# Row-tiled low-order score matmuls for the latent attention units, with a shared shifted copy of the queries

A Trainium2 kernel in Tile, reviewed for correctness before it was run.

## The reference

~~~python
import jax, jax.numpy as jnp
from jax import lax
import numpy as np
D_MODEL = 2048
BATCH = 1
SEQ = 256
DEPTH = 2
GRID_W = 64
CTX_LEN = 256
N_BRANCH = 4
BRANCH_W = 512
HEAD_DIM = 64
NA_HEADS = BRANCH_W // HEAD_DIM
NA_WIN_ROWS = 8
NA_WIN_COLS = 16
POOL_SIZES = (2, 4, 8, 16)
POOL_GROUP = BRANCH_W // len(POOL_SIZES)
GQA_Q_HEADS = BRANCH_W // HEAD_DIM
GQA_KV_HEADS = 2
Q_BLOCK = 128
ROPE_THETA = 10000.0
CONV_WIDTH = 31
EPS = 1e-6
PROJ_PARTS = (
    ("a_k", BRANCH_W), ("a_v", BRANCH_W),
    ("c_k", GQA_KV_HEADS * HEAD_DIM), ("c_v", GQA_KV_HEADS * HEAD_DIM),
    ("a_q", BRANCH_W), ("c_q", BRANCH_W),
    ("a_gate", BRANCH_W), ("b_in", BRANCH_W), ("b_gate", BRANCH_W),
    ("c_gate", BRANCH_W), ("d_glu", 2 * BRANCH_W), ("d_gate", BRANCH_W),
    ("merge", N_BRANCH * D_MODEL),
)
KV_COLS = 2 * BRANCH_W + 2 * GQA_KV_HEADS * HEAD_DIM
IN_COLS = sum(w for _, w in PROJ_PARTS)
kernel_name = "hybrid_parallel_gated_diffusion_block"
def split_proj(p):
    out = {}
    off = 0
    for name, w in PROJ_PARTS:
        if off + w > p.shape[-1]:
            break
        out[name] = p[..., off:off + w]
        off += w
    return out
def rms_norm(x, g):
    xf = x.astype(jnp.float32)
    y = xf * lax.rsqrt(jnp.mean(xf * xf, axis=-1, keepdims=True) + EPS)
    return (y * g).astype(x.dtype)
def layer_norm(x, g, b):
    xf = x.astype(jnp.float32)
    mu = jnp.mean(xf, axis=-1, keepdims=True)
    var = jnp.mean(jnp.square(xf - mu), axis=-1, keepdims=True)
    return ((xf - mu) * lax.rsqrt(var + EPS) * g + b).astype(x.dtype)
def modulate(x, g, shift, scale):
    return rms_norm(x, g) * (1 + scale) + shift
def _rope_axis(x, pos):
    half = x.shape[-1] // 2
    freqs = ROPE_THETA ** (-jnp.arange(half, dtype=jnp.float32) / half)
    ang = pos.astype(jnp.float32)[:, None] * freqs[None, :]
    cos = jnp.cos(ang)[:, None, :]
    sin = jnp.sin(ang)[:, None, :]
    xf = x.astype(jnp.float32)
    x1, x2 = xf[..., :half], xf[..., half:]
    return jnp.concatenate([x1 * cos - x2 * sin, x2 * cos + x1 * sin], axis=-1).astype(x.dtype)
def rope_2d(x, rows, cols):
    a = x.shape[-1] // 2
    return jnp.concatenate([_rope_axis(x[..., :a], rows), _rope_axis(x[..., a:], cols)], axis=-1)
def neighbourhood_attention(q, k, v, k_ctx, v_ctx, rpb):
    B, S, H, hd = q.shape
    R = S // GRID_W
    wr = min(NA_WIN_ROWS, R)
    r = jnp.arange(R)
    row_start = jnp.clip(r - wr // 2, 0, R - wr)
    band_rows = row_start[:, None] + jnp.arange(wr)[None, :]
    cq = jnp.arange(GRID_W)
    col_start = jnp.clip(cq - NA_WIN_COLS // 2, 0, GRID_W - NA_WIN_COLS)
    kc = jnp.arange(GRID_W)
    col_ok = (kc[None, :] >= col_start[:, None]) & (kc[None, :] < col_start[:, None] + NA_WIN_COLS)
    row_off = band_rows - r[:, None] + (NA_WIN_ROWS - 1)
    col_off = jnp.clip(kc[None, :] - cq[:, None], -(NA_WIN_COLS - 1), NA_WIN_COLS - 1) + (NA_WIN_COLS - 1)
    bias = rpb[:, row_off[:, None, :, None], col_off[None, :, None, :]].astype(jnp.float32)
    bias = jnp.where(col_ok[None, None, :, None, :], bias, -jnp.inf)
    scale = hd ** -0.5
    qg = q.reshape(B, R, GRID_W, H, hd)
    kg = k.reshape(B, R, GRID_W, H, hd)[:, band_rows]
    vg = v.reshape(B, R, GRID_W, H, hd)[:, band_rows]
    s_band = jnp.einsum('brqhd,brjkhd->bhrqjk', qg, kg).astype(jnp.float32) * scale + bias[None]
    s_ctx = jnp.einsum('brqhd,bchd->bhrqc', qg, k_ctx).astype(jnp.float32) * scale
    nb = wr * GRID_W
    s = jnp.concatenate([s_band.reshape(B, H, R, GRID_W, nb), s_ctx], axis=-1)
    p = jax.nn.softmax(s, axis=-1).astype(v.dtype)
    p_band = p[..., :nb].reshape(B, H, R, GRID_W, wr, GRID_W)
    p_ctx = p[..., nb:]
    o = jnp.einsum('bhrqjk,brjkhd->brqhd', p_band, vg) + jnp.einsum('bhrqc,bchd->brqhd', p_ctx, v_ctx)
    return o.reshape(B, S, H, hd)
def dense_attention(q, k, v):
    B, L, Hq, hd = q.shape
    Hk = k.shape[2]
    qg = q.reshape(B, L, Hk, Hq // Hk, hd)
    s = jnp.einsum('bqkgd,bnkd->bkgqn', qg, k).astype(jnp.float32) * (hd ** -0.5)
    p = jax.nn.softmax(s, axis=-1).astype(v.dtype)
    return jnp.einsum('bkgqn,bnkd->bqkgd', p, v).reshape(B, L, Hq, hd)
def gqa_latent_attention(q, k, v, k_ctx, v_ctx):
    B, S, Hq, hd = q.shape
    k_all = jnp.concatenate([k, k_ctx], axis=1)
    v_all = jnp.concatenate([v, v_ctx], axis=1)
    nblk = S // Q_BLOCK
    qb = jnp.moveaxis(q.reshape(B, nblk, Q_BLOCK, Hq, hd), 1, 0)
    o = lax.map(lambda qi: dense_attention(qi, k_all, v_all), qb)
    return jnp.moveaxis(o, 0, 1).reshape(B, S, Hq, hd)
def multiscale_pool(u, w_pool, pool_scale):
    B, L, W = u.shape
    uf = u.astype(jnp.float32)
    csum = jnp.concatenate([jnp.zeros((B, 1, W), jnp.float32), jnp.cumsum(uf, axis=1)], axis=1)
    t = jnp.arange(L)
    outs = []
    for gi, ksz in enumerate(POOL_SIZES):
        sl = slice(gi * POOL_GROUP, (gi + 1) * POOL_GROUP)
        lo = jnp.clip(t - ksz // 2, 0, L - 1)
        hi = jnp.clip(t + ksz - 1 - ksz // 2, 0, L - 1)
        cg = csum[..., sl]
        mean = (cg[:, hi + 1] - cg[:, lo]) / (hi - lo + 1).astype(jnp.float32)[None, :, None]
        d = (mean - uf[..., sl]).astype(u.dtype)
        outs.append(d @ w_pool[gi])
    return jnp.concatenate(outs, axis=-1) * pool_scale
def conformer_conv(glu_in, conv_w, conv_b, ln_g, ln_b, w_pw):
    a, g = jnp.split(glu_in, 2, axis=-1)
    u = a * jax.nn.sigmoid(g)
    y = lax.conv_general_dilated(
        u, conv_w[:, None, :].astype(u.dtype), window_strides=(1,),
        padding=((CONV_WIDTH // 2, CONV_WIDTH // 2),),
        dimension_numbers=('NWC', 'WIO', 'NWC'), feature_group_count=BRANCH_W) + conv_b
    y = jax.nn.silu(layer_norm(y, ln_g, ln_b))
    return y @ w_pw
def branch_merge(p, o_a, o_b, o_c, o_d, w_branch, w_out):
    outs = (o_a * jax.nn.silu(p['a_gate']), o_b * jax.nn.silu(p['b_gate']),
            o_c * jax.nn.silu(p['c_gate']), o_d * jax.nn.silu(p['d_gate']))
    gates = jax.nn.sigmoid(p['merge'])
    y = 0
    for bi in range(N_BRANCH):
        y = y + gates[..., bi * D_MODEL:(bi + 1) * D_MODEL] * (outs[bi] @ w_branch[bi])
    return y @ w_out
def setup_inputs(seed: int = 0) -> dict:
    key = jax.random.key(seed)
    ks = jax.random.split(key, 24)
    f = jnp.float32
    nrm = lambda k, shape, s: jax.random.normal(k, shape, f) * s
    return {
        "x": nrm(ks[0], (BATCH, SEQ, D_MODEL), 1.0),
        "c": nrm(ks[1], (BATCH, D_MODEL), 1.0),
        "ctx": nrm(ks[2], (BATCH, CTX_LEN, D_MODEL), 1.0),
        "c_ctx": nrm(ks[3], (D_MODEL,), 1.0),
        "w_ada": nrm(ks[4], (DEPTH, D_MODEL, 3 * D_MODEL), D_MODEL ** -0.5),
        "b_ada": nrm(ks[5], (DEPTH, 3 * D_MODEL), 0.01),
        "g_pre": 1.0 + nrm(ks[6], (DEPTH, D_MODEL), 0.05),
        "g_post": 1.0 + nrm(ks[7], (DEPTH, D_MODEL), 0.05),
        "w_in": nrm(ks[8], (DEPTH, D_MODEL, IN_COLS), D_MODEL ** -0.5),
        "na_rpb": nrm(ks[9], (DEPTH, NA_HEADS, 2 * NA_WIN_ROWS - 1, 2 * NA_WIN_COLS - 1), 0.1),
        "pool_w": nrm(ks[10], (DEPTH, len(POOL_SIZES), POOL_GROUP, POOL_GROUP), POOL_GROUP ** -0.5),
        "pool_scale": 1.0 + nrm(ks[11], (DEPTH, BRANCH_W), 0.1),
        "q_norm": 1.0 + nrm(ks[12], (DEPTH, HEAD_DIM), 0.05),
        "k_norm": 1.0 + nrm(ks[13], (DEPTH, HEAD_DIM), 0.05),
        "conv_w": nrm(ks[14], (DEPTH, CONV_WIDTH, BRANCH_W), CONV_WIDTH ** -0.5),
        "conv_b": nrm(ks[15], (DEPTH, BRANCH_W), 0.01),
        "conv_ln_g": 1.0 + nrm(ks[16], (DEPTH, BRANCH_W), 0.05),
        "conv_ln_b": nrm(ks[17], (DEPTH, BRANCH_W), 0.01),
        "conv_pw": nrm(ks[18], (DEPTH, BRANCH_W, BRANCH_W), BRANCH_W ** -0.5),
        "w_branch": nrm(ks[19], (DEPTH, N_BRANCH, BRANCH_W, D_MODEL), BRANCH_W ** -0.5),
        "w_out": nrm(ks[20], (DEPTH, D_MODEL, D_MODEL), D_MODEL ** -0.5),
    }
def reference(x, c, ctx, c_ctx, w_ada, b_ada, g_pre, g_post, w_in, na_rpb, pool_w, pool_scale,
              q_norm, k_norm, conv_w, conv_b, conv_ln_g, conv_ln_b, conv_pw, w_branch, w_out):
    B, S, _ = x.shape
    Cn = ctx.shape[1]
    t = jnp.arange(S)
    rows = t // GRID_W
    cols = t % GRID_W
    hd = HEAD_DIM
    for l in range(DEPTH):
        last = l == DEPTH - 1
        shift, scale, gate = jnp.split(jax.nn.silu(c) @ w_ada[l] + b_ada[l], 3, axis=-1)
        shift_c, scale_c, gate_c = jnp.split(jax.nn.silu(c_ctx) @ w_ada[l] + b_ada[l], 3, axis=-1)
        h = modulate(x, g_pre[l], shift[:, None], scale[:, None])
        hc = modulate(ctx, g_pre[l], shift_c, scale_c)
        p = split_proj(h @ w_in[l])
        pc = split_proj(hc @ (w_in[l, :, :KV_COLS] if last else w_in[l]))
        ka_c = pc['a_k'].reshape(B, Cn, NA_HEADS, hd)
        va_c = pc['a_v'].reshape(B, Cn, NA_HEADS, hd)
        kc_c = rms_norm(pc['c_k'].reshape(B, Cn, GQA_KV_HEADS, hd), k_norm[l])
        vc_c = pc['c_v'].reshape(B, Cn, GQA_KV_HEADS, hd)
        o_a = neighbourhood_attention(p['a_q'].reshape(B, S, NA_HEADS, hd), p['a_k'].reshape(B, S, NA_HEADS, hd),
                                      p['a_v'].reshape(B, S, NA_HEADS, hd), ka_c, va_c, na_rpb[l])
        o_b = multiscale_pool(p['b_in'], pool_w[l], pool_scale[l])
        qc = rope_2d(rms_norm(p['c_q'].reshape(B, S, GQA_Q_HEADS, hd), q_norm[l]), rows, cols)
        kc = rope_2d(rms_norm(p['c_k'].reshape(B, S, GQA_KV_HEADS, hd), k_norm[l]), rows, cols)
        vc = p['c_v'].reshape(B, S, GQA_KV_HEADS, hd)
        o_c = gqa_latent_attention(qc, kc, vc, kc_c, vc_c)
        o_d = conformer_conv(p['d_glu'], conv_w[l], conv_b[l], conv_ln_g[l], conv_ln_b[l], conv_pw[l])
        y = branch_merge(p, o_a.reshape(B, S, BRANCH_W), o_b, o_c.reshape(B, S, BRANCH_W), o_d,
                         w_branch[l], w_out[l])
        x_next = x + gate[:, None] * rms_norm(y, g_post[l])
        if not last:
            o_a_c = dense_attention(pc['a_q'].reshape(B, Cn, NA_HEADS, hd), ka_c, va_c)
            o_b_c = multiscale_pool(pc['b_in'], pool_w[l], pool_scale[l])
            qc_c = rms_norm(pc['c_q'].reshape(B, Cn, GQA_Q_HEADS, hd), q_norm[l])
            o_c_c = dense_attention(qc_c, kc_c, vc_c)
            o_d_c = conformer_conv(pc['d_glu'], conv_w[l], conv_b[l], conv_ln_g[l], conv_ln_b[l], conv_pw[l])
            y_c = branch_merge(pc, o_a_c.reshape(B, Cn, BRANCH_W), o_b_c, o_c_c.reshape(B, Cn, BRANCH_W),
                               o_d_c, w_branch[l], w_out[l])
            ctx = ctx + gate_c * rms_norm(y_c, g_post[l])
        x = x_next
    return x
_drawn_inputs = setup_inputs
def setup_inputs(seed=0):
    import zlib
    import numpy as np
    out = dict(_drawn_inputs(seed))
    spreads = {}
    factors = {'b_ada': 3.121,
     'na_rpb': 8.0,
     'q_norm': 8.0,
     'k_norm': 8.0,
     'conv_b': 8.0,
     'conv_ln_g': 2.957,
     'conv_ln_b': 8.0}
    for name, (base, spread) in spreads.items():
        noise = np.random.default_rng([zlib.crc32(name.encode()), seed]).standard_normal(out[name].shape)
        drawn = base * np.exp(spread * noise) if base else spread * noise
        out[name] = __import__('jax').numpy.asarray(drawn.astype(out[name].dtype))
    for name, factor in factors.items():
        out[name] = (out[name] * factor).astype(out[name].dtype)
    return out
~~~

## The kernel before

This version passed the check below.

Parts that the change does not touch are left out, as marked.

~~~python
from contextlib import ExitStack
from collections import deque
import numpy as np
import concourse.bass as bass
import concourse.tile as tile
from concourse import mybir
from concourse._compat import with_exitstack
F32 = mybir.dt.float32
F32R = mybir.dt.float32r
AF = mybir.ActivationFunctionType
ALU = mybir.AluOpType
AX = mybir.AxisListType
D = 2048
NK = 16
EPS = 1e-6
TAPS = 31
POOLS = (2, 4, 8, 16)
PARTS = (("a_k", 512), ("a_v", 512), ("c_k", 128), ("c_v", 128), ("a_q", 512), ("c_q", 512),
         ("a_gate", 512), ("b_in", 512), ("b_gate", 512), ("c_gate", 512), ("d_glu", 1024),
         ("d_gate", 512), ("merge", 8192))
OFF = {}
_o = 0
# ... lines 23 to 25 left out
KO = ([("b_in", i) for i in range(4)] + [("a_k", i) for i in range(3)],
      [("b_in", i) for i in range(4)] + [("b_gate", i) for i in range(4)])
GLU = [("d_glu", i + 4 * s) for i in range(4) for s in range(2)]
# ... lines 29 to 33 left out
PROJ = ([("a_k", 3)] + _seq("a_q", "a_v", "b_gate", "c_k", "c_v", "c_q", "a_gate", "c_gate",
                                       "d_glu"),
        _seq("d_glu", "a_q", "c_q", "a_k", "a_v", "c_k", "c_v", "a_gate", "c_gate"))
LATE = _seq("d_gate")
ADA_AT = ("a_gate", "c_gate", "d_glu")
CONV_AT = ((2, 2), (0, 12))
MORDER = ((1, 0, 2, 3), (1, 3, 0, 2))
BR = "abcd"
CST = {}
# ... lines 43 to 47 left out
NCST = _o
class Step:
    __slots__ = ("unit", "half", "mm", "post", "pre", "pulls", "again", "cap")
    def __init__(self, unit, half, mm, post=None, pre=None, pulls=("", ""), again=False, cap=1.9):
        self.unit, self.half, self.mm, self.post, self.pre = unit, half, mm, post, pre
        self.pulls, self.again, self.cap = pulls, again, cap
class Unit:
    def __init__(self, src, widths, raw="raw", split="w", keep=False):
        self.src, self.widths, self.keep = src, widths, keep
        self.rpool, self.spool = raw, split
# ... lines 58 to 60 left out
class Kernel:
    NU = 73
    NRAW = 3
    NHI, NLO, LOOK = 4, 3, 3
    SLOW = 12
    KEPT = 14
    EARLY = (6, 14)
    def __init__(self, ctx, tc, a, out):
# ... lines 69 to 71 left out
        pool = lambda n, b, **k: ctx.enter_context(tc.tile_pool(name=n, bufs=b, **k))
        self.cp = pool("const", 1)
        self.rp = pool("raw", self.NRAW)
        self.hp = pool("whi", self.NHI)
# ... lines 76 to 89 left out
    def u(self, p="u", dt=F32):
        return self.up.tile([128, 512], dt, name=self.nm(p), tag="u")
# ... lines 92 to 99 left out
    def ps(self, p="p"):
        return self.pp.tile([128, 512], F32, name=self.nm(p), tag="b")
    def sm(self, n):
        return self.sp.tile([128, 64], F32, name=self.nm("sm"), tag="sm")[:, 0:n]
    def const(self, name, w, dt=F32):
        return self.cp.tile([128, w], dt, name=name)
# ... lines 106 to 111 left out
    def spend(self, w):
        c = w * 0.00105 + 0.2
        self.spent += c
        if self.spent + c > self.cap:
            self.spent = 0
            return True
        return False
    def split(self, hi, lo, src, lag=False):
        self.S.copy(hi, src)
        sub = lambda: self.V.tensor_tensor(lo, src, hi.bitcast(F32), ALU.subtract)
        self.defer(sub) if lag else sub()
    def mm3(self, out, wh, wl, xh, xl, first, last):
        mm = self.T.matmul
        mm(out, wh, xh, start=first, stop=False)
        mm(out, wh, xl, start=False, stop=False)
        mm(out, wl, xh, start=False, stop=last)
    def cst(self, l, name, i=0, n=1):
        o, _ = CST[name]
        return self.cs[:, l * NCST + o + i:l * NCST + o + i + n]
    def rstd(self, src, n, inv):
        V = self.V
# ... lines 133 to 151 left out
    def add(self, unit, half, mm, **k):
        if unit not in self.units[-2:]:
            self.units.append(unit)
        self.prog.append(Step(unit, half, mm, **k))
    def later(self, d, fn):
        self.later_q.append([self.j + d, fn])
    def pull(self, q):
        i = 0
        while i < len(q):
# ... lines 161 to 165 left out
            i += 1
            if not light:
                break
        return i > 0
    def need(self, fn, what):
        n = 0
        if not fn():
            self.flush()
        while not fn():
            assert self.pull(self.side) or self.pull(self.back), what
            self.flush()
# ... lines 177 to 179 left out
    def raw_dma(self, i):
        x = self.units[i]
        n = sum(x.widths)
        x.raw = self.u("raw") if x.rpool == "u" else self.rp.tile([128, 2048], F32, name=self.nm("raw"), tag="raw")
        self.nc.sync.dma_start(x.raw[:, 0:n], x.src)
    def run(self):
# ... lines 186 to 196 left out
        def ahead(i, n):
            if i >= len(prog) or i > self.j + (self.LOOK if self.j > self.SLOW else 1) or prog[i].unit.raw is None:
                return False
            if prog[i].again or prog[i].unit.spool == "u":
                return True
            return len({(id(p.unit), p.half) for p in prog[self.j:i + 1] if p.unit.spool == "w"}) <= n
        def piece(i, pool, n, dt_op):
            x, h = prog[i].unit, prog[i].half
            w, o = x.widths[h], sum(x.widths[:h])
            if x.spool == "w":
                t = [pool.tile([128, 1024], F32R, name=self.nm(n), tag=n)[:, 0:w]]
            else:
                t = [self.u(n, F32R)[:, 0:512] for _ in range(w // 512)]
            w //= len(t)
            for k, d in enumerate(t):
                dt_op(d, x.raw[:, o + k * w:o + (k + 1) * w], k)
            return t
        def hi_op(i):
            x, h = prog[i].unit, prog[i].half
            if prog[i].again:
                return
            x.hi[h] = piece(i, self.hp, "wh", lambda d, r, k: self.S.copy(d, r))
        def lo_op(i):
            nonlocal busy
            x, h = prog[i].unit, prog[i].half
            if prog[i].again:
                return
            x.lo[h] = piece(i, self.lp, "wl", lambda d, r, k: self.V.tensor_tensor(
                d, r, x.hi[h][k].bitcast(F32), ALU.subtract))
            left[id(x)] -= 1
            if not left[id(x)]:
                busy -= x.rpool != "u"
                dmas()
        self.setup()
        for self.j, st in enumerate(prog):
            self.flush()
            while ahead(nl, self.NLO) or nl <= self.j:
                while nh <= nl or (nh == nl + 1 and ahead(nh, self.NHI)):
                    hi_op(nh)
                    nh += 1
                lo_op(nl)
                nl += 1
            for fn in post:
                fn()
            post = []
            due = [f for f in self.later_q if f[0] <= self.j]
            self.later_q = [f for f in self.later_q if f[0] > self.j]
            for _, fn in due:
                fn()
            if st.pre:
                st.pre()
            hi, lo = st.unit.hi[st.half], st.unit.lo[st.half]
            if st.again or not st.unit.keep:
                del st.unit.hi[st.half], st.unit.lo[st.half]
            if st.unit.spool == "w":
                hi, lo = hi[0], lo[0]
            self.cap = st.cap
            for part in range(2):
                if part:
                    self.flush()
                for c in st.pulls[part]:
                    self.pull(self.side if c == "s" else self.back)
                st.mm(hi, lo, part)
            if st.post:
                post.append(st.post)
        self.flush()
        for fn in post:
            fn()
        self.flush()
        return self.log
    def setup(self):
        nc, a, V, S = self.nc, self.a, self.V, self.S
        self.cs = self.const("cs", 2 * NCST)
        self.ct = self.const("ct", 32)
        self.ident = self.const("ident", 128)
        self.onesr = self.const("onesr", 128, F32R)
        self.ones = self.const("ones", 128)
        self.perm = self.const("perm", 128)
        self.hsum = self.const("hsum", 50, F32R)
        self.row1 = self.const("row1", 32, F32R)
        self.sx = self.const("sx", 8)
        self.ab = [self.const(f"ab{l}", 64) for l in range(2)]
        self.gg = [self.const(f"gg{l}", 32) for l in range(2)]
        self.sc = self.const("sc", 32)
        self.sc4 = self.const("sc4", 64, F32R)
        self.hlf = self.const("hlf", 2 * (4 * TAPS + 8))
        nc.sync.dma_start(self.ct, a["cT"])
        self.x = []
        for k in range(NK):
            t = self.u("x")
            nc.sync.dma_start(t, a["xT"][k])
            self.x.append(t)
        for i, n in enumerate(("ident", "cst", "perm")):
            nc.sync.dma_start(self.cs if n == "cst" else getattr(self, n), a[n])
            self.raw_dma(i)
        hsum = self.u("heads")
        nc.sync.dma_start(hsum[:, 0:96], a["hsum"])
        V.memset(self.ones, 1.0)
        th = self.sm(32)
        S.activation(th, self.ct, AF.Tanh, scale=0.5)
        V.scalar_tensor_tensor(self.sc, th, 1.0, self.ct, ALU.add, ALU.mult)
        V.tensor_scalar(self.sc, self.sc, 0.5, None, ALU.mult)
        s4 = self.sc4.rearrange("p (n h) -> p n h", h=2)
        V.tensor_copy(s4[:, :, 0], self.sc)
        V.tensor_tensor(s4[:, :, 1], self.sc, s4[:, :, 0].bitcast(F32), ALU.subtract)
        sq = None
        for k in range(NK):
            t = self.u("sq")
            S.activation(t, self.x[k], AF.Square)
            if k:
                V.tensor_tensor(sq, sq, t, ALU.add)
            else:
                sq = t
        st = {}
        def sums():
            p = st["p"] = self.ps()
            self.tok_sums(sq, 512, p)
        def rstd():
            V.tensor_copy(self.sx, st["p"][:, 0:8])
            st["r"] = self.rstd(self.sx, 8, 1.0 / D)
        def bcast():
            p = st["p"] = self.ps()
            self.tok_bcast(st["r"], 512, p)
        def copy():
            self.R = self.u("R")
            S.copy(self.R, st.pop("p"))
        self.j = 0
        for i, fn in zip((0, 2, 4, 5), (sums, rstd, bcast, copy)):
            self.later(i, fn)
        V.tensor_copy(self.onesr, self.ones)
        self.later(4, lambda: self.setup_consts(hsum))
    def setup_consts(self, hsum):
        V = self.V
        V.tensor_copy(self.hsum, hsum[:, 0:50])
        V.tensor_copy(self.row1, hsum[:, 64:96])
        for l in range(2):
            V.tensor_scalar(self.cst(l, "b_scale", 0, 16), self.cst(l, "b_scale", 0, 16), 1.0, None, ALU.add)
            V.tensor_scalar(self.hlf[:, l * 132:l * 132 + 124], self.cst(l, "conv_w", 0, 124), 0.5, None, ALU.mult)
            V.tensor_scalar(self.hlf[:, l * 132 + 124:l * 132 + 132], self.cst(l, "ln_g", 0, 8), 0.5, None, ALU.mult)
    def mod_cols(self, l, k, scale, shift):
        ab = self.ab[l].rearrange("p (k c s) -> p k c s", c=2, s=2)
        self.V.tensor_scalar(ab[:, k, 0, :], scale, self.cst(l, "b_scale", k), self.cst(l, "g_pre", k),
                             ALU.add, ALU.mult)
        self.V.tensor_scalar(ab[:, k, 1, :], shift, self.cst(l, "b_shift", k), None, ALU.add)
    def modulate(self, l, k, s, out, xn):
        ab = self.ab[l].rearrange("p (k c s) -> p k c s", c=2, s=2)
        self.S.activation(out, xn, AF.Identity, scale=ab[:, k, 0, s:s + 1], bias=ab[:, k, 1, s:s + 1])
    def startup(self):
        V, S, T = self.V, self.S, self.T
        self.hh, self.hl = [None] * NK, [None] * NK
        def build(k):
            xn = self.x[k]
            for s in range(2):
                self.modulate(0, k, s, xn[:, s * 256:(s + 1) * 256], xn[:, s * 256:(s + 1) * 256])
            hi, lo = self.u("hh", F32R), self.u("hl", F32R)
            self.split(hi, lo, xn, lag=True)
# ... lines 353 to 355 left out
        def ada(g, q, half):
            def mm(hi, lo, i):
# ... lines 358 to 360 left out
                w = self.sc4[:, 4 * rb:4 * rb + 4]
                T.matmul(pa[g][0:4, :], w, hi[i], start=rb == 0, stop=False)
                T.matmul(pa[g][0:4, :], w, lo[i], start=False, stop=rb == 15)
            return mm
        def ada_post(g):
            def post():
                row = self.u("row")
                S.copy(row[0:4, :], pa.pop(g)[0:4, :])
                def cols():
                    pc = self.ps()
                    for j in range(4):
                        T.matmul(pc[:, 4 * j:4 * j + 4], row[0:4, j * 128:(j + 1) * 128], self.ident[0:4, 0:4],
                                 is_transpose=True)
                    for i in range(2):
# ... lines 375 to 388 left out
        def kout(k, h):
            def mm(hi, lo, part):
                for c in (((0, 1), (2, 3)), ((4, 5), (6,)))[h][part]:
                    if k == 0:
                        pk[c] = self.ps("pk")
                    s = slice((c - 4 * h) * 128, (c - 4 * h + 1) * 128)
                    self.mm3(pk[c], hi[:, s], lo[:, s], self.hh[k][0], self.hl[k][0], k == 0, k == 15)
            return mm
# ... lines 397 to 419 left out
    def store(self, l, n, i, p):
        V, S = self.V, self.S
        L = self.L
        T = L["T"] if n not in ("a_k", "a_v", "c_k", "c_v") else 512
# ... lines 424 to 442 left out
        else:
            t = self.slot(n, i, T)
            S.copy(t, p)
            L[n, i] = t
    def slot(self, key, i, T, dt=F32):
        L = self.L
        if T == 512:
            return self.u(key, dt)[:, :]
        k = ("half", key, i // 2)
        if k not in L:
            L[k] = self.u(key, dt)
        return L[k][:, (i % 2) * 256:(i % 2) * 256 + 256]
    def try_gate(self, b, i):
        L = self.L
        if (b, i) in L["gate"] and (b, i) in L["outr"] and (b, i) not in L["done"]:
            t = L["gate"].pop((b, i))
            o = L["outr"][b, i]
# ... lines 460 to 464 left out
    def proj_mm(self, box, xh, xl, T, half, nk=8):
        def mm(hi, lo, part):
            if half == 0 and part == 0:
                box.append(self.ps("pm"))
            XH, XL = xh(), xl()
            for i in range(part * nk // 2, (part + 1) * nk // 2):
                k = half * nk + i
                s = slice(i * 128, (i + 1) * 128)
                o = 0
                n = len(XH[k])
                for e, (ph, pl) in enumerate(zip(XH[k], XL[k])):
                    w = ph.shape[-1]
                    wh, wl = (hi[:, s], lo[:, s]) if not isinstance(hi, list) else (
                        t[i // 4][:, i % 4 * 128:i % 4 * 128 + 128] for t in (hi, lo))
                    self.mm3(box[0][:, o:o + w], wh, wl, ph, pl, k == 0 and e == 0,
# ... lines 480 to 482 left out
    def pool_task(self, l):
        L, V, S, T = self.L, self.V, self.S, self.T
        W = L["T"]
# ... lines 486 to 499 left out
        def finish(g, acc):
# ... lines 501 to 504 left out
            def mm():
                d["p"] = self.ps()[:, 0:W]
                s = slice(g * 128, (g + 1) * 128)
                self.mm3(d["p"], ph[:, s], pl[:, s], d["h"], d["l"], True, True)
            def evac():
# ... lines 510 to 541 left out
    def conv_task(self, l):
        L, V, S, T = self.L, self.V, self.S, self.T
        W = L["T"]
# ... lines 545 to 580 left out
        p = self.ps()[:, 0:W]
        T.matmul(p, self.onesr, th, start=True, stop=False)
        T.matmul(p, self.onesr, tl, start=False, stop=True)
        yield
        for i in range(4):
# ... lines 586 to 622 left out
        L["conv"] = sh, sl
        self.hold = False
    def conv_pw(self, l):
        x = Unit(self.a["convpw"][l], [1024, 1024])
        def mm(half):
            def f(hi, lo, part):
                L = self.L
                W = L["T"]
                c = 2 * half + part
                if c == 0:
                    self.need(lambda: "conv" in L, "conv")
                sh, sl = L["conv"]
                p = L["cp", c] = self.ps()[:, 0:W]
                for k in range(4):
                    s = slice((part * 4 + k) * 128, (part * 4 + k + 1) * 128)
                    self.mm3(p, hi[:, s], lo[:, s], sh[k], sl[k], k == 0, k == 3)
            return f
        def post(half):
            def f():
                L = self.L
                for c in (2 * half, 2 * half + 1):
                    o = self.slot("od", c, L["T"])
                    self.S.activation(o, L.pop(("cp", c)), AF.Copy, scale=0.5)
                    self.out_ready("d", c, o)
                if half:
                    del L["conv"]
            return f
        for half in range(2):
            self.add(x, half, mm(half), post=post(half))
    def attn(self, units):
        n = len(units)
        at = lambda i: units[i] if 0 <= i < n else None
        units[0]["prep"][0]()
        yield
        units[0]["prep"][1]()
        yield
        for i in range(n + 3):
            x, y, z = at(i), at(i - 1), at(i - 2)
            if z:
                self.att_ev(z, 1)
            if x:
                self.att_s(x)
            nx = at(i + 1)
            nx = nx["prep"] if nx and nx["prep"] else None
            if nx:
                nx[0]()
            yield
            if z:
                self.att_pv(z)
            if y:
                self.att_tr(y, 0 if y["lat"] else 1)
            if x:
                self.att_soft(x)
            if nx:
                nx[1]()
            yield
            if z:
                self.att_out(z)
            if y and y["lat"]:
                self.att_ev(y, 0)
                self.att_tr(y, 1)
            if x:
                self.att_norm(x)
            yield
    def att_s(self, x):
        q, kd, kl = (x["pair"][n][x["row"] // 64] for n in ("q", "kd", "kl"))
        if x["lat"]:
            ss = [self.ps("s")[:, :] for _ in range(2)]
        else:
            p = self.ps("s")
            ss = [p[:, 0:256], p[:, 256:512]]
        q0, k0 = (0, 0) if x["lat"] else (256, 256)
        for t in range(2):
            c = slice(q0 + t * 128, q0 + (t + 1) * 128)
            self.T.matmul(ss[t], q[:, c], kd[:, k0:512], start=True, stop=False)
            self.T.matmul(ss[t], q[:, c], kl[:, k0:512], start=False, stop=True)
        x["ss"] = ss
    def stack(self, src, w):
        r = self.us(2, w, "qs", F32R)
        for h, t in enumerate(r):
            a, b = slice(64 * h, 64 * h + 64), slice(64 - 64 * h, 128 - 64 * h)
            self.S.copy(t[a], src[a])
            self.defer(lambda t=t, a=a, b=b: self.V.tensor_tensor(t[b], src[a], t[a].bitcast(F32), ALU.subtract))
        return r
    def double(self, src):
        kd, kl = [self.u("kd", F32R) for _ in range(2)], [self.u("kl", F32R) for _ in range(2)]
        for h in range(2):
            a, b = slice(64 * h, 64 * h + 64), slice(64 - 64 * h, 128 - 64 * h)
            for o in (a, b):
                self.S.copy(kd[h][o], src[a])
            def low(t=kd[h], a=a, b=b, d=kl[h]):
                for o in (a, b):
                    self.V.tensor_tensor(d[o], src[a], t[a].bitcast(F32), ALU.subtract)
            self.defer(low)
        return kd, kl
    def vstack(self, p3, h):
        t = self.u("vs", F32R)
        t3 = t.rearrange("p (t f) -> p t f", t=4)
        self.split(t3[:, :, 0:64], t3[:, :, 64:128], p3[:, :, h * 64:(h + 1) * 64], lag=True)
        return [t[:, k * 128:(k + 1) * 128] for k in range(4)]
    def att_soft(self, x):
        V, S = self.V, self.S
        ss = x.pop("ss")
        st = x["st"] = self.sm(8)
        b = x["pair"].get("bias") if x["lat"] else None
        P = x["P"] = self.us(2, 512 if x["lat"] else 256, "P")
        for t in range(2):
            if b:
                V.scalar_tensor_tensor(ss[t][:, 0:256], b[x["row"] // 64][:, t * 256:(t + 1) * 256], 8.0,
                                       ss[t][:, 0:256], ALU.mult, ALU.add)
            V.tensor_reduce(st[:, t:t + 1], ss[t], axis=AX.X, op=ALU.max)
            V.tensor_scalar(st[:, 2 + t:3 + t], st[:, t:t + 1], -0.125, None, ALU.mult)
            S.activation(P[t], ss[t], AF.Exp, scale=0.125, bias=st[:, 2 + t:3 + t], accum_out=st[:, 4 + t:5 + t])
    def att_norm(self, x):
        st, P = x.pop("st"), x["P"]
        self.V.reciprocal(st[:, 6:8], st[:, 4:6])
        for t in range(2):
            self.S.activation(P[t], P[t], AF.Copy, scale=st[:, 6 + t:7 + t])
    def att_tr(self, x, c):
        o = 256 * c if x["lat"] else 0
        p = x["pt", c] = self.ps("pt")
        for k in range(2):
            for t in range(2):
                self.T.matmul(p[:, k * 256 + t * 128:k * 256 + t * 128 + 128],
                              x["P"][t][:, o + k * 128:o + (k + 1) * 128], self.ident, is_transpose=True)
        if c:
            del x["P"]
    def att_ev(self, x, c):
        x["th", c], x["tl", c] = self.u("th", F32R), self.u("tl", F32R)
        self.split(x["th", c], x["tl", c], x.pop(("pt", c)), lag=True)
    def att_pv(self, x):
        p = x["o"] = self.ps("o")[:, 0:256]
        vs = x["pair"]["vs"][x["row"] // 64]
        cs = (0, 1) if x["lat"] else (1,)
        for c in cs:
            for k in range(2):
                kt = 2 * c + k
                t = slice(k * 256, (k + 1) * 256)
                self.T.matmul(p, vs[kt], x["th", c][:, t], start=c == cs[0] and k == 0, stop=False)
                self.T.matmul(p, vs[kt], x["tl", c][:, t], start=False, stop=c == 1 and k == 1)
    def att_out(self, x):
        b, i = x["out"]
        p = x.pop("o")
        key = ("oatt", b, i)
        L = self.L
        if key not in L:
            L[key] = self.slot("o" + b, i, L["T"])
            L["cnt", b, i] = 0
        r = slice(x["row"], x["row"] + 64)
        o = 0 if x["lat"] else 256
        t = self.us(1, 256, "oo")[0]
        self.S.copy(t[0:64, :], p[64:128, :])
        def add():
            self.V.tensor_tensor(L[key][r, o:o + 256], p[0:64, :], t[0:64, :], ALU.add)
            L["cnt", b, i] += 1
            if L["cnt", b, i] == 2 * L["T"] // 256:
                self.out_ready(b, i, L.pop(key))
        self.defer(add)
    def load_bias(self, l, h):
# ... lines 782 to 784 left out
    def units_a(self, l):
        L = self.L
        W = L["T"]
        r = []
        for p in range(4):
            pair = {}
            def prep(p=p, pair=pair):
                pair["bias"] = [self.load_bias(l, 2 * p + h) for h in range(2)]
                pair["q"] = self.stack(L.pop(("a_q", p)), W)
                pair["kd"], pair["kl"] = self.double(L.pop(("a_k", p)))
                pair["vs"] = [[v[(2 * p + h) // 4][:, (2 * p + h) % 4 * 128:(2 * p + h) % 4 * 128 + 128]
                               for v in L["a_v"]] for h in range(2)]
                if p == 3:
                    del L["a_v"]
            f = (prep, lambda: None)
            for h in range(2):
                for lat in ([True, False] if W == 512 else [True]):
                    r.append(dict(pair=pair, row=64 * h, lat=lat, out=("a", p), prep=f))
                    f = None
        return r
    def tok_major(self, v):
        p = self.ps("vt")
        for t in range(4):
            s = slice(t * 128, (t + 1) * 128)
            self.T.matmul(p[:, s], v[:, s], self.ident, is_transpose=True)
        return p
    def attn_a(self, l):
        yield from self.attn(self.units_a(l))
    def attn_c(self, l):
        L, V, S, T = self.L, self.V, self.S, self.T
        W = L["T"]
# ... lines 816 to 822 left out
        gs = [self.cst(l, "k_norm")] + [self.cst(l, "q_norm")] * 4
        ss = self.ps("ss")
        sq = {}
        def square(i):
# ... lines 827 to 830 left out
        def sums(i):
            for e, t in enumerate(sq.pop(i)):
                T.matmul(ss[0:10, 0:wd[i]], self.hsum[:, 10 * i:10 * i + 10], t, start=i == 0 and e == 0,
                         stop=i == 4 and e == 1)
        for todo in ((0, 1), (2, 3), (4,), ()):
# ... lines 836 to 843 left out
        v, q, r, h = v[0:10, :], q[0:10, :], r[0:10, :], h[0:10, :]
        V.tensor_scalar(v, ss[0:10, :], 1.0 / 64, EPS, ALU.mult, ALU.add)
        S.activation(q, v, AF.Sqrt)
        yield
        for i in range(2):
            S.copy(hexp[i][0:10, 0:384], he[i][0:10, 0:384])
        V.reciprocal(r, q)
        V.tensor_tensor(h, r, r, ALU.mult)
# ... lines 852 to 862 left out
        def expand(i):
            p = pe[i] = self.ps("pe")[:, 0:wd[i]]
            e = hexp[i // 3][0:10, (i % 3) * 128:(i % 3 + 1) * 128]
            T.matmul(p, e, rh[:, 0:wd[i]], start=True, stop=False)
            T.matmul(p, e, rl[:, 0:wd[i]], start=False, stop=True)
        def norm(i):
            V.scalar_tensor_tensor(src[i], src[i], gs[i], pe.pop(i), ALU.mult, ALU.mult)
# ... lines 870 to 879 left out
        for i in range(10):
# ... lines 881 to 883 left out
            if i == 6:
                kd, kl = self.double(src[0])
            if i == 8:
                vt = self.tok_major(L.pop(("c_v", 0)))
# ... lines 888 to 892 left out
        for q in range(4):
            g = q // 2
            pair = dict(kd=[kd[g]] * 2, kl=[kl[g]] * 2, vs=[vv[g]] * 2)
            def prep(q=q, pair=pair):
                pair["q"] = self.stack(src[q], W)
                src[q] = None
            f = (prep, lambda: None)
            for h in range(2):
                for lat in ([True, False] if W == 512 else [True]):
                    us.append(dict(pair=pair, row=64 * h, lat=lat, out=("c", q), prep=f))
                    f = None
        yield from self.attn(us)
    def ada_task(self, kind):
        V, T = self.V, self.T
# ... lines 907 to 933 left out
        for g in range(n):
# ... lines 935 to 954 left out
            fin += finish(g, accs)
            self.busy = False
            if g == n - 1 or self.hold:
                while fin:
                    yield
                    fin.popleft()()
        yield
        row = self.u("row")
        self.S.copy(row[0:16, :], rows[0:16, :])
        yield
        pc = self.ps()
        for j in range(4):
            T.matmul(pc[:, 16 * j:16 * j + 16], row[0:16, j * 128:(j + 1) * 128], self.ident[0:16, 0:16],
                     is_transpose=True)
        for g in range(n):
# ... lines 970 to 982 left out
    def layer_proj(self, l, parts):
        rate = self.rate
        for n, i in parts:
# ... lines 986 to 992 left out
            T = 512 if kv or l == 0 else 256
            if l == 1 and not kv:
                xh, xl = (lambda: [t[0:1] for t in self.hh]), (lambda: [t[0:1] for t in self.hl])
            else:
# ... lines 997 to 1005 left out
            for half in range(2):
                self.add(x, half, self.proj_mm(box, xh, xl, T, half), post=post if half else None,
                         pre=pre if l == 1 and (n, i) == ("a_k", 0) and half == 0 else None,
                         pulls=("s", "b") if l == 0 and n == "d_gate" else rate[l, "kv" if kv else "p"] if l or n not in
                         ADA_AT else ("s", "sb"),
                         cap=1.1 if l == 1 and not kv else 1.9)
    def values(self, l, g):
        x = Unit(self.a["wv"][4 * l + g], [1024, 1024])
        def mm(half):
            def f(hi, lo, part):
                L = self.L
                k = 4 * g + 2 * half + part
                if k == 0:
                    L["pv"] = [self.ps("pv") for _ in range(4)]
                w = slice(part * 512, part * 512 + 512)
                for t in range(4):
                    n = self.hh[k][0].shape[-1] // 128
                    c = slice(t % n * 128, t % n * 128 + 128)
                    self.mm3(L["pv"][t], self.hh[k][t // n][:, c], self.hl[k][t // n][:, c], hi[:, w], lo[:, w],
                             k == 0, k == NK - 1)
            return f
        def post():
            L = self.L
# ... lines 1029 to 1038 left out
    def layer_merge(self, l):
        T = 512 if l == 0 else 256
        V, S = self.V, self.S
# ... lines 1042 to 1044 left out
        for bi, b in enumerate(MORDER[l]):
# ... lines 1046 to 1048 left out
            def begin(b=b, o=o):
                L = self.L
# ... lines 1051 to 1059 left out
            def branch(f0, o=o, bp=bp):
                def mm(hi, lo, c):
                    p = self.ps("pb")[:, 0:T]
                    for k in range(4):
                        s = slice((c * 4 + k) * 128, (c * 4 + k + 1) * 128)
                        self.mm3(p, hi[:, s], lo[:, s], o["h"][k], o["l"][k], k == 0, k == 3)
                    bp[f0 + c] = p
# ... lines 1067 to 1096 left out
    def ysplit(self, l, k):
        T = 512 if l == 0 else 256
# ... lines 1099 to 1101 left out
    def layer_out(self, l):
        T = 512 if l == 0 else 256
        S = self.S
        zg = self.zg[l] = [[None] * (NK // 2) for _ in range(2)]
        def begin():
# ... lines 1107 to 1109 left out
            for k in range(NK):
                if self.y[l][k] is not None:
                    self.ysplit(l, k)
            self.need(lambda: f"g{l}" in self.ada_done, f"gate {l}")
# ... lines 1114 to 1117 left out
        def evac(f, box, streams):
# ... lines 1119 to 1123 left out
            n = 256 * len(streams)
            h = slice(f % 2 * 256, f % 2 * 256 + 256)
            sq = self.us(1, n, "sq")[0]
            S.activation(sq, p[:, 0:n], AF.Square)
# ... lines 1128 to 1150 left out
        def steps(x, f, streams, again):
# ... lines 1152 to 1154 left out
            else:
                c = slice(streams[0] * 256, streams[0] * 256 + 256)
                yh, yl = (lambda: [[t[:, c]] for t in self.yh]), (lambda: [[t[:, c]] for t in self.yl])
            for half in range(2):
# ... lines 1159 to 1163 left out
        for f in range(NK):
            keep = l == 0 and f >= self.KEPT
            x = Unit(self.a["wm"][self.wi], [1024, 1024], keep=keep, split="w" if f == NK - 1 or not keep else "u")
            self.wi += 1
            steps(x, f, [0] if keep else list(range(T // 256)), False)
            if keep:
                kept[f] = x
# ... lines 1171 to 1183 left out
    def tail0(self):
        V, S = self.V, self.S
# ... lines 1186 to 1246 left out
        def ctx_task():
# ... lines 1248 to 1255 left out
            R = self.u("R")[:, 0:256]
            p = self.ps()
            self.tok_bcast(r, 256, p)
            S.copy(R, p[:, 0:256])
            yield
            xs, sq = [], []
# ... lines 1262 to 1276 left out
            t = self.sm(4)
            S.copy(t, p[:, 4:8])
            V.tensor_tensor(t, t, p[:, 0:4], ALU.add)
            r = self.rstd(t, 4, 1.0 / D)
# ... lines 1281 to 1285 left out
            yield
            S.copy(R2, p[:, 0:256])
            yield
            for g in range(G + 1):
# ... lines 1290 to 1295 left out
            self.ctx_ready = True
        self.ctx_ready = self.lat_ready = False
        self.side.append(lat_task())
        self.ctx_task = ctx_task
    def start1(self):
        pk = {}
        def kout(k):
            def mm(hi, lo, part):
                for c in range(4 * part, 4 * part + 4):
                    if k == 0 and c % 2 == 0:
                        pk[c // 2] = self.ps("pk")
                    s = slice(c * 128, (c + 1) * 128)
                    o = pk[c // 2][:, (c % 2) * 256:(c % 2) * 256 + 256]
                    self.mm3(o, hi[:, s], lo[:, s], self.hh[k][0], self.hl[k][0], k == 0 and c % 2 == 0,
# ... lines 1310 to 1315 left out
        def pre(k):
            if k == 0:
                self.need(lambda: self.lat_ready, "lat 1")
                self.side.append(self.ctx_task())
            if k < 12:
# ... lines 1321 to 1326 left out
    def tail1(self):
        V = self.V
# ... lines 1329 to 1333 left out
        R = p[:, 0:256].unsqueeze(1).to_broadcast([128, 2, 256])
# ... lines 1335 to 1342 left out
    def build(self):
# ... lines 1344 to 1348 left out
        self.ada_done = set()
        self.hold = self.busy = False
        self.y, self.zg = {}, {}
        self.new_layer(0)
# ... lines 1353 to 1373 left out
def layout(inp):
# ... lines 1375 to 1381 left out
    for l in range(2):
        sh, sc, ga = np.split(inp["b_ada"][l], 3)
        cw = inp["conv_w"][l].reshape(TAPS, 4, 128).transpose(2, 1, 0).reshape(128, 4 * TAPS)
        cst += [_cols(sc), _cols(sh), _cols(ga), _cols(inp["g_pre"][l]), _cols(inp["g_post"][l]),
                _cols(inp["pool_scale"][l]), cw, _cols(inp["conv_b"][l]), _cols(inp["conv_ln_g"][l]),
                _cols(inp["conv_ln_b"][l]), np.tile(inp["q_norm"][l], 2)[:, None],
                np.tile(inp["k_norm"][l], 2)[:, None]]
    a["cst"] = np.concatenate(cst, 1)
    def ada_cols(l, cols):
        w = np.concatenate([w_ada[l][:, c:c + 128] for c in cols], 1)
        return w.reshape(NK, 128, 512)
    pair = lambda g: [D + 256 * g, 256 * g, D + 256 * g + 128, 256 * g + 128]
    gate = lambda g: [2 * D + 512 * g + 128 * i for i in range(4)]
    a["ada0"] = np.concatenate([ada_cols(0, pair(g)).reshape(4, 4, 128, 512).transpose(0, 2, 1, 3).reshape(4, 128, 2048)
                                for g in range(8)])
    a["adaD"] = np.stack([ada_cols(0, gate(g)) for g in range(4)] + [ada_cols(1, pair(g)) for g in range(8)]
                         + [ada_cols(1, gate(g)) for g in range(4)])
    col = lambda n, i: OFF[n] + 128 * i
# ... lines 1400 to 1453 left out
    for ksz in POOLS:
        lo = np.clip(t - ksz // 2, 0, 255)
        hi = np.clip(t + ksz - 1 - ksz // 2, 0, 255)
        inv.append(np.tile((f32(1) / (hi - lo + 1).astype(f32))[None, :], (128, 1)))
    a["invc"] = np.stack([np.concatenate(inv[0:2], 1), np.concatenate(inv[2:4], 1)])
    return {n: np.ascontiguousarray(v) for n, v in a.items()}
def kernel(**inputs):
    import concourse.bacc as bacc
    from concourse.bass_utils import run_bass_kernel_spmd
    arrays = layout({n: np.asarray(v) for n, v in inputs.items()})
    nc = bacc.Bacc("TRN2", target_bir_lowering=False, num_devices=1)
    args, feed = {}, {}
    for n, v in arrays.items():
        feed[f"in_{n}_dram"] = v
        args[n] = nc.dram_tensor(f"in_{n}_dram", v.shape, mybir.dt.from_np(v.dtype), kind="ExternalInput").ap()
    out = nc.dram_tensor("out_0_dram", (D, 256), F32, kind="ExternalOutput").ap()
# ... lines 1470 to 1474 left out
~~~

## The change

In a latent attention unit, the correction matmul against the low part of K used all 128 rows, although only the 64 rows holding the high part of Q carry a term worth keeping. The change runs that correction at K=64: query tile 0 uses its own row half, and query tile 1 uses a copy of its high part placed in the opposite half. `double` already puts the low part of K in both halves, so the two short matmuls fall in different row groups and different PSUM banks and can overlap in the array. The shifted queries live in one small constant tile that `stack` refills for each pair of heads; context units keep the old form.

~~~diff
--- before.py
+++ after.py
@@ -273,8 +273,9 @@
         self.ones = self.const("ones", 128)
         self.perm = self.const("perm", 128)
         self.hsum = self.const("hsum", 50, F32R)
         self.row1 = self.const("row1", 32, F32R)
+        self.qo = [self.const(f"qo{i}", 128, F32R) for i in range(1)]
         self.sx = self.const("sx", 8)
         self.ab = [self.const(f"ab{l}", 64) for l in range(2)]
         self.gg = [self.const(f"gg{l}", 32) for l in range(2)]
         self.sc = self.const("sc", 32)
@@ -694,17 +695,26 @@
         q0, k0 = (0, 0) if x["lat"] else (256, 256)
         for t in range(2):
             c = slice(q0 + t * 128, q0 + (t + 1) * 128)
             self.T.matmul(ss[t], q[:, c], kd[:, k0:512], start=True, stop=False)
-            self.T.matmul(ss[t], q[:, c], kl[:, k0:512], start=False, stop=True)
+            if not x["lat"]:
+                self.T.matmul(ss[t], q[:, c], kl[:, k0:512], start=False, stop=True)
+        if x["lat"]:
+            a = slice(x["row"], x["row"] + 64)
+            b = slice(64 - x["row"], 128 - x["row"])
+            self.T.matmul(ss[0], q[a, 0:128], kl[a, :], start=False, stop=True)
+            self.T.matmul(ss[1], x["pair"]["q"][2][b, 0:128], kl[b, :], start=False, stop=True)
         x["ss"] = ss
     def stack(self, src, w):
         r = self.us(2, w, "qs", F32R)
+        o = self.qo[0]
+        for h in range(2):
+            self.S.copy(o[64 - 64 * h:128 - 64 * h, 0:128], src[64 * h:64 * h + 64, 128:256])
         for h, t in enumerate(r):
             a, b = slice(64 * h, 64 * h + 64), slice(64 - 64 * h, 128 - 64 * h)
             self.S.copy(t[a], src[a])
             self.defer(lambda t=t, a=a, b=b: self.V.tensor_tensor(t[b], src[a], t[a].bitcast(F32), ALU.subtract))
-        return r
+        return r + [o]
     def double(self, src):
         kd, kl = [self.u("kd", F32R) for _ in range(2)], [self.u("kl", F32R) for _ in range(2)]
         for h in range(2):
             a, b = slice(64 * h, 64 * h + 64), slice(64 - 64 * h, 128 - 64 * h)
~~~

## The check

The check is the build for the chip, then a run in the instruction-level simulator with its race detector on. The run must end, and the outputs must be finite and agree with the reference within bounds. The ways it can end:

A. it passes
B. a data race: two accesses to the same memory (SBUF, PSUM or DRAM) that nothing orders, a PSUM bank conflict among them
C. a semaphore race: a wait that different increments can meet, or an increment or clear that is not ordered with a wait and can change what the wait sees
D. deadlock or hang: instructions wait on each other for ever, whether the build finds the cycle, the simulator stops, or the run times out
E. NaN or inf turns up in an output or on the way
F. wrong values: finite, but they differ from the reference by more than the check allows
G. a read of memory that was never written or still holds another tile's data, or an access out of bounds
H. the build refuses the kernel: no space, an operand or instruction that the hardware rules do not allow, or a check of the builder such as low-precision accumulation
I. the chip stops the program with an error

## The review, before the run

**Layout of the shifted copy.** `stack` writes `o[64 - 64 * h:128 - 64 * h, 0:128]` from `src[64 * h:64 * h + 64, 128:256]`.
- Head 0's second query tile goes to partitions 64..127, and head 1's goes to 0..63.
- `att_s` uses `b = slice(64 - x["row"], 128 - x["row"])`, which is 64..127 for row 0 and 0..63 for row 64. The two agree.
- Latent tokens are columns 0..255 (`q0 = 0`), so 128:256 is tile t=1. In layer 1 `src` is 256 wide, so the slice stays in bounds.
- The two copies cover all 128 partitions and all 128 columns of `qo`, so nothing unwritten is read.

**K operand.** `double` loops `for o in (a, b)` for `kl[h]`, so both halves hold the low part of the same head. For the grouped branch, `kl=[kl[g]] * 2` is doubled in the same way. Each new matmul has lhsT and rhs on the same 64 partitions, starting at 0 or 64, which are legal row-tile starts.

**PSUM.** A latent unit takes two full banks, `ss = [self.ps("s")[:, :] for _ in range(2)]`.
- Each bank gets one K=128 matmul with `start=True` and one K=64 matmul with `stop=True`. Both cover 128 output partitions by 512 columns, so every written bit is set before the accumulation.
- The Trainium skill's PSUM page warns against two row tiles writing one bank at once. Here they write different banks.
- A short matmul shares rows with the K=128 matmul into its own bank, and PE matmuls finish in program order.
- Interleaving open groups across banks is already done in `values`.

**Reuse of the single `qo[0]`.** This place deserves the least trust.
- Inside one generator, iteration i calls `att_s(x)` before `nx[0]()`. Only a pair's first unit carries a `prep`.
- With W=512 the units are h0 lat, h0 ctx, h1 lat, h1 ctx. The next refill is emitted after the fourth unit's scores, so both latent reads come first.
- With W=256 it is emitted after the second unit. Tile tracks the write after read between the PE read and the ScalarE copy.
- The remaining question is whether `attn_a` and `attn_c` can alternate, since both use the same tile. `pull` passes from an unfinished task to a later one only when the step was `light`. Every yield in `attn` is bare, which suggests that a running attention is not overtaken in its queue. Some queue code is not shown, so a small chance of finite wrong scores remains.

**Ordering with deferred work.** The `o` copies are emitted immediately. The low parts of Q and K are still deferred and flushed before the next `att_s`, as before.

**Slots and deadlock.** No new `u` or PSUM tile is taken. The last reader of `src` is still the deferred subtract. The new dependencies all point backward in emission order, so they add no cycle.

**Space.** `qo` adds 512 B per partition. The visible pools come to:
- 73 × 2 KiB + 3 × 8 KiB + 4 × 4 KiB + 3 × 4 KiB = 198 KiB.
- About 6.4 KiB of visible constants.
- The small pool, whose depth is not shown, at 256 B per buffer.

The Trainium skill's SBUF page gives about 208 KiB usable. With 11 small buffers roughly 700 B is left, so one 512 B tile fits; with 13 it would not. This is tight, but a single tile is plausible.

**Numerics.** The low·low term is dropped for latent scores, as `mm3` already does everywhere. The copy into the F32R tile rounds the same way as `self.S.copy(t[a], src[a])`. The norm gains of 8 put grouped logits around 64 in magnitude after scaling. Even with a coarse 8-bit high part, the dropped term is about 2^-18 of each product, or a few 1e-4 in the logit. That is about the size of the rounding left in the low parts.

**Other checks.**
- `return r + [o]` needs `us` to return a list. Its uses fit that, and indices 0 and 1 still select the per-head tiles.
- Partition-shifting ScalarE copies already occur in `double`.
- `kl[a, :]` is 512 wide and matches the output bank.

Chances: A 80, B 2, C 1, D 2, E 1, F 6, G 1, H 6, I 1.

Forecast: A

## The result

The version passed the check. It also gave the right result on a Trainium2 chip.

## An earlier try

An earlier version of this change deadlocked:

~~~text
DeadlockException: Deadlock detected!
Tile raw3110_18537 (needed by I-18538, InstDMACopy from kernel.py::184) is waiting for a slot of tag 'raw' of pool 'raw' (bufs=3); all of that tag's slots are held by raw3056_18247, raw3070_18332, raw3090_18439.
Tile p3113_18555 (needed by I-18556, InstMatmult from kernel.py::125) is waiting for a slot of tag 'b' of pool 'ps' (bufs=8); all of that tag's slots are held by p3106_18505, p3107_18520, p3112_18542, pb3077_18372, pm3086_18405, rows2341_12926, s3093_18444, s3094_18445.
Tile kl3102_18463 (needed by I-18485, InstTensorTensor from kernel.py::724) is waiting for a slot of tag 'u' of pool 'u' (bufs=73); all of that tag's slots are held by P3074_18349, P3075_18350, a_k2797_16064, a_k2805_16183, a_q2702_15293, aacc2449_13551, ag2860_16824, ag2873_16955, bias3038_18147, bias3095_18450, bias3096_18452, c_k2846_16633, c_q2727_15446, c_q2753_15597, c_v2853_16759, cg2886_17086, cg2899_17217, hh2501_13890, hh2510_13923, hh2525_14002, hh2535_14073, hh2545_14144, hh2554_14213, hh2563_14282, hh2572_14351, hl2502_13891, hl2511_13924, hl2526_14003, hl2536_14074, hl2546_14145, [cut]
[cut]
~~~

From that version to this one:

~~~diff
--- before.py
+++ after.py
@@ -268,18 +268,19 @@
         nc, a, V, S = self.nc, self.a, self.V, self.S
         self.cs = self.const("cs", 2 * NCST)
         self.ct = self.const("ct", 32)
         self.ident = self.const("ident", 128)
         self.onesr = self.const("onesr", 128, F32R)
         self.ones = self.const("ones", 128)
         self.perm = self.const("perm", 128)
         self.hsum = self.const("hsum", 50, F32R)
         self.row1 = self.const("row1", 32, F32R)
+        self.qo = [self.const(f"qo{i}", 128, F32R) for i in range(1)]
         self.sx = self.const("sx", 8)
         self.ab = [self.const(f"ab{l}", 64) for l in range(2)]
         self.gg = [self.const(f"gg{l}", 32) for l in range(2)]
         self.sc = self.const("sc", 32)
         self.sc4 = self.const("sc4", 64, F32R)
         self.hlf = self.const("hlf", 2 * (4 * TAPS + 8))
         nc.sync.dma_start(self.ct, a["cT"])
         self.x = []
         for k in range(NK):
@@ -699,19 +700,19 @@
                 self.T.matmul(ss[t], q[:, c], kl[:, k0:512], start=False, stop=True)
         if x["lat"]:
             a = slice(x["row"], x["row"] + 64)
             b = slice(64 - x["row"], 128 - x["row"])
             self.T.matmul(ss[0], q[a, 0:128], kl[a, :], start=False, stop=True)
             self.T.matmul(ss[1], x["pair"]["q"][2][b, 0:128], kl[b, :], start=False, stop=True)
         x["ss"] = ss
     def stack(self, src, w):
         r = self.us(2, w, "qs", F32R)
-        o = self.us(1, 256, "qo", F32R)[0]
+        o = self.qo[0]
         for h in range(2):
             self.S.copy(o[64 - 64 * h:128 - 64 * h, 0:128], src[64 * h:64 * h + 64, 128:256])
         for h, t in enumerate(r):
             a, b = slice(64 * h, 64 * h + 64), slice(64 - 64 * h, 128 - 64 * h)
             self.S.copy(t[a], src[a])
             self.defer(lambda t=t, a=a, b=b: self.V.tensor_tensor(t[b], src[a], t[a].bitcast(F32), ALU.subtract))
         return r + [o]
     def double(self, src):
         kd, kl = [self.u("kd", F32R) for _ in range(2)], [self.u("kl", F32R) for _ in range(2)]
~~~

## Which parts matter

Each of these was run through the same check:

- the change without its part at lines 698 to 698 (from `self.T.matmul(ss[t], q[:, c], kl[:, k0:512], start=False, stop=True)`) of the kernel before: passed the check

## Why

**Slot pressure is the place the earlier try decides.** That try differed only in where the shifted query copy lives: `o = self.us(1, 256, "qo", F32R)[0]` instead of `o = self.qo[0]`. It deadlocked, with `kl3102_18463` waiting for a slot of tag `u`, all 73 of which were held.

In `units_a`, one `prep` first runs `load_bias`, then `stack`, then `double`. So the extra tile comes before that pair's `kl` in code order. It must stay alive until the pair's last latent unit has read it in `att_s`. That is one more long-lived tile, taken just ahead of four more requests for `kd` and `kl`.

The printed holders with smaller numbers, such as `bias3095_18450` and `P3074_18349`, come earlier in code order than `kl3102`. The score banks `s3093_18444` and `s3094_18445` are also earlier. A latent unit's score banks are last read by the `Exp` in `att_soft`, which writes new `P` tiles. In `attn`, `att_soft(x)` follows `nx[0]()`, so those `P` tiles come after the next pair's `kl` in first-write order when a prep falls between and its deferred subtracts, which first write `kl`, are flushed before `att_soft` runs. That fits the banks being stuck behind the `u` wait. The holder list is cut, so the whole cycle cannot be closed from the text. What the runs settle is that moving this one tile out of the `u` tag removed the deadlock.

**The single `qo` tile is refilled at the right time.** `attn` emits `self.att_s(x)` before `nx[0]()`, and only a pair's first unit carries a `prep`. With W = 256 the pair has two latent units, and the refill follows the second unit's scores in the same trip. With W = 512 it follows the fourth unit's scores, one trip after the last latent read. Tile then orders the ScalarE copy after the matmul's read. Calling `nx[0]()` before `att_s(x)` would, at W = 256, give the low matmul of head 1's second query tile the next pair's queries: finite but wrong scores (not run).

**Halves agree.** `stack` writes head h at `64 - 64 * h:128 - 64 * h`, and `att_s` reads `slice(64 - x["row"], 128 - x["row"])`. `double` fills both halves of `kl`, so rows `b` of the key operand hold the same head. Reading `qo` at `a` would multiply the other head's queries (not run).

**Accumulation groups.** The new order opens both groups with `start=True` before either low matmul. That is safe only because a latent unit takes two banks, `ss = [self.ps("s")[:, :] for _ in range(2)]`. A context unit puts both tiles in one bank. The Trainium skill's page "PSUM — Partial Sum Buffer" states that a starting matmul clears the written-bits of the whole bank in the quadrants it writes. There, the second start would make the first group's low matmul overwrite its high part. The line `if not x["lat"]:` keeps the old order for context units. Giving context units the new order in their one bank would give wrong values on the chip (not run).

**Numbers.** The old low matmul gave Q-high times K-low plus Q-low times K-low; the new one drops the second term. `mm3` already drops the same kind of term.

**The run with a part left out.** Line 698 is replaced by seven lines in one block. If that whole block is put back, the scores are the old ones while `stack` still fills `qo` and returns three entries. That passed, so the fill and the longer list are harmless alone. It says nothing about the new reads; the pass of the full version covers those.

**Not settled.** The lines of `pull` that choose between tasks are left out, so the code does not prove that two attention tasks never alternate over the one `qo`. The depth of the small pool is also left out; that 512 B per partition fits is shown only by the build.

## On a chip

The simulator pass alone leaves open whether short matmuls on different row groups really overlap without a bank collision; two row tiles writing one bank × quadrant at the same time raise an error or give wrong sums, and the code gives them separate banks. Here the chip run also gave the right result, but no timing is shown, so the gain from the overlap is open.

## The review in hindsight

The forecast was right. The deciding step was "No new `u` or PSUM tile is taken." The earlier try shows how much rested on it: the same change with the tile in `u` deadlocked. The walk over the refill order at W = 512 and W = 256 is also sound.

One reason beside it is weak: "The new dependencies all point backward in emission order, so they add no cycle." Data dependencies point backward, but a slot wait ends only after the holder's last access, which can lie later in the code. Taken alone, the argument would therefore not have ruled out the earlier try. Here `qo` is a constant tile with no other tile competing for its slot, and the passing run shows that no cycle was added.

The review called the open groups safe because the banks differ, which is correct. It did not say why context units must keep the old order: their two score tiles share one bank.

## What to carry to other kernels

When a change needs one more buffer in a kernel whose shared tag is nearly full, count how long the new tile lives and which tiles are first written right after it. A small dedicated tile can remove the slot wait; then check that every read of one fill is emitted before the next fill. When matmul groups that each begin with `start=True` are reordered so that two are open at once, check that each has its own PSUM bank or its own quadrants, because a starting matmul clears the written-bits of the whole bank in the quadrants it writes.
